# A change to a kernel

A Trainium2 kernel in raw Bass. Each change is traced through the code before it is run; then its result is given, and at the end why.

## The inputs

From the reference program:

~~~python
D_MODEL = 1024
BATCH = 1
SEQ = 256
DEPTH = 2
N_META = 16
HEAD_DIM = 64
N_Q_HEADS = 8
N_KV_HEADS = 2
GROUP = N_Q_HEADS // N_KV_HEADS
ATTN_WIDTH = N_Q_HEADS * HEAD_DIM
KV_WIDTH = N_KV_HEADS * HEAD_DIM
WINDOW = 128
BLOCK = 128
CONV_CH = D_MODEL // 2
CONV_WIDTH = 31
N_BUCKETS = 32
MAX_DISTANCE = 128
D_FF = 2816
N_EXPERTS = 8
TOP_K = 2
D_EXPERT = 1408
N_DENSE = (DEPTH + 1) // 2
N_MOE = DEPTH // 2
ALPHA = (2 * DEPTH) ** 0.25
BETA = (8 * DEPTH) ** -0.25
LN_EPS = 1e-5
Q_END = ATTN_WIDTH
K_END = Q_END + KV_WIDTH
V_END = K_END + KV_WIDTH
GLU_END = V_END + 2 * CONV_CH
GA_END = GLU_END + D_MODEL
GC_END = GA_END + D_MODEL
IN_WIDTH = GC_END
GRID_W = 64
CTX_LEN = 256
N_MIXERS = 2
N_HEADS = 16
HEAD_DIM_2 = D_MODEL // N_HEADS
NA_KH = 8
NA_KW = 16
NA_QCB = NA_KW
NA_KCB = 2 * NA_KW
WA_KV_HEADS = 4
WA_GROUPS = N_HEADS // WA_KV_HEADS
WA_WINDOW = 128
WA_BLOCK = 128
FFN_RES = 0.5
ROPE_BASE = 10000.0
N_MOD = 9
ALPHA_2 = (2 * DEPTH) ** 0.25
NEG_INF = -1e30
def setup_inputs(seed=0):
    out = dict(first_inputs(seed))
    for name, value in second_inputs(seed + 1).items():
        if name != "x":
            out[name + "_2"] = value
    return out
def setup_inputs(seed=0):
    import zlib
    import numpy as np
    out = dict(_drawn_inputs(seed))
    spreads = {}
    factors = {'conv_b': 4.659,
     'conv_ln_g': 14.112,
     'conv_ln_b': 26.286,
     'sinks': 23.664,
     'ctx_2': 121.39,
     'b_mod_2': 7.934,
     'na_rpb_2': 64.0,
     'wa_sinks_2': 143.894,
     'rel_bias': 2.817,
     'c_ctx_2': 3.21}
    for name, (base, spread) in spreads.items():
        noise = np.random.default_rng([zlib.crc32(name.encode()), seed]).standard_normal(out[name].shape)
        drawn = base * np.exp(spread * noise) if base else spread * noise
        out[name] = __import__('jax').numpy.asarray(drawn.astype(out[name].dtype))
    for name, factor in factors.items():
        out[name] = (out[name] * factor).astype(out[name].dtype)
    return out
~~~

## The kernel

This version passes the check below. Parts that the changes do not touch are left out, as marked.

~~~python
import math
from contextlib import ExitStack, nullcontext
import numpy as np
import concourse.bass as bass
import concourse.mybir as mybir
F32 = mybir.dt.float32
F32R = mybir.dt.float32r
U32 = mybir.dt.uint32
ACT = mybir.ActivationFunctionType
ALU = mybir.AluOpType
AX_X = mybir.AxisListType.X
P = 128
D = 1024
KC = D // P
NMETA, SEQ, CTX = 16, 256, 256
# ... lines 16 to 23 left out
D_EXP = 1408
KH = D_EXP // P
DOWN_CUT = 6
N_EXP = 8
CONVC = 512
KCV = CONVC // P
TAPS = 31
# ... lines 31 to 35 left out
PIECES = 2
PIECE_SLOTS = 4
PIECE_W = 1024
AHEAD = 2
BANK_SETS = 4
LAT, CTXT, BOTH = (NMETA, SEQ), (L1, CTX), (NMETA, T2)
FIRST_UPS = 8
W_STEP = 2048
WIN_TILES = [3, 4, 5, 6, 0, 1, 2] + list(range(7, 15))
CONV_FROM, CONV_TAPS = 4, 3
MOD_STEPS = 2 * 9 * D // 256
MOD_PER_EXPERT = MOD_STEPS // N_EXP
# ... lines 48 to 58 left out
V_DW = V_CB + 8
V_BM = V_DW + 2 * KCV * TAPS
V_END = V_BM + 144
# ... lines 62 to 95 left out
class Phase:
    def __init__(self, name, prev, n_iter, kinds, cols, last, steps=None):
        self.steps = steps
        self.name, self.n_iter, self.kinds, self.cols, self.n, self.last = name, n_iter, kinds, cols, len(kinds), last
# ... lines 100 to 110 left out
    def piece(self, i, s, h):
        return self.p0 + PIECES * s + h + i * self.pieces
    def piece_slot(self, s, h):
        return (PIECES * s + h) % PIECE_SLOTS
    def evacs(self, kind, i, s):
        if kind == "d":
            return self.d0 + self.kinds[:s].count("d") + i * self.kinds.count("d")
        return self.a0 + s - self.kinds[:s].count("d") + i * (self.n - self.kinds.count("d"))
# ... lines 119 to 139 left out
        before = self.prev if isinstance(i, int) and i == 0 else self
        follow = before.pieces - 1 - max(x for x in range(before.pieces) if x % PIECE_SLOTS == q)
        return self.piece(i, 0, 0) - follow
    def bank_user(self, i, s):
        if s >= BANK_SETS:
            kind = self.kinds[s - BANK_SETS]
            return kind, self.evacs(kind, i, s - BANK_SETS + 1)
        kind = self.kinds[-1]
        after = self.n - 1 - max(x for x in range(self.n) if x % BANK_SETS == s)
        assert set(self.kinds[self.n - BANK_SETS:]) == {kind}
        return kind, self.evacs(kind, i, 0) - after
def expert_steps(first_ups, sweeps):
    lat_ctx = [LAT, CTXT]
    steps = [("u", 0, k, r) for r in lat_ctx for k in range(first_ups)]
# ... lines 154 to 160 left out
def plan():
    ph = {}
    prev = None
    full, down = [W_STEP] * KH, [D_EXP] * KC
    def add(name, n_iter, kinds, cols=None, steps=None):
        nonlocal prev
# ... lines 167 to 176 stand in the diff
        add(f"wout{i}", 1, "dddd")
# ... lines 178 to 184 stand in the diff
    add_steps("wo0", "d", linear_steps(list(range(4)) * 2, [LAT] * 4 + [CTXT] * 4))
    add_steps("fb0", "d", expert_steps(FIRST_UPS, True))
    add_steps("fa1", "d", expert_steps(FIRST_UPS, True))
    add_steps("waqkv", "a", linear_steps(list(range(6)) + [4, 5], [LAT] * 6 + [CTXT] * 2))
    add("wo1", 1, "dddd")
    add("fb1", 2, "d" * 19, full + down)
    return ph
class HalfNorm:
# ... lines 193 to 196 left out
        self.c0 = (LAT, CTXT)[half][0]
# ... lines 198 to 203 left out
    def base(self, c=0):
# ... lines 205 to 213 left out
def half_norms(ph):
    long = dict(var=3, rstd=3, make={4: (0, 3, 0, 1), 5: (3, 5, 1, 3), 6: (5, 7, 3, 5), 7: (7, 8, 5, 8)})
    up = dict(var=2, rstd=2, make={3: (0, 2, 0, 1), 4: (2, 4, 1, 3), 5: (4, 6, 3, 5), 6: (6, 8, 5, 8)})
    short = dict(var=2, rstd=2, make={2: (0, 2, 0, 1), 3: (2, 8, 1, 8)})
    six = dict(var=2, rstd=2, make={3: (0, 3, 0, 2), 4: (3, 6, 2, 5), 5: (6, 8, 5, 8)})
    last = {n: ph[n].n - KC for n in ("fa0", "fb0", "fa1")}
# ... lines 220 to 223 left out
class Tally:
    def __init__(self, sem):
        self.sem, self.n, self.off = sem, 0, 0
    def inc(self, ins, by=1):
        self.n += by
        ins.then_inc(self.sem, by)
        return ins
    @property
    def value(self):
        return self.n + self.off
def build(nc, ins, out):
    ph = plan()
# ... lines 236 to 242 left out
    with ctx:
        def sb(name, shape, dt=F32, where=None):
            return (where or ctx).enter_context(nc.sbuf_tensor(name, shape, dt))
        def sem(name):
            return ctx.enter_context(nc.semaphore(name))
        RAW = sb("RAW", [P, RAW_SLOTS, W_STEP])
        WH = [sb(f"WH{h}", [P, PIECE_W], F32R) for h in range(PIECE_SLOTS)]
        WL = [sb(f"WL{h}", [P, PIECE_W], F32R) for h in range(PIECE_SLOTS)]
        H = sb("H", [P, KC, TALL])
# ... lines 252 to 258 stand in the diff
        VEC = sb("VEC", [P, V_END])
        MOD = sb("MOD", [P, 2, MOD_STEPS, 2])
        RT = sb("RT", [P, KC, N_EXP])
        CC = sb("CC", [P, KC, 2])
        SCF = sb("SCF", [P, KC, 2])
# ... lines 264 to 276 left out
        MX8 = sb("MX8", [P, 2, 8])
        IX8 = sb("IX8", [P, 2, 8], U32)
        IXF = sb("IXF", [P, 2, 8])
# ... lines 280 to 285 stand in the diff
            HIDH = sb("HIDH", [P, KH, T2], F32R, region)
# ... lines 287 to 294 stand in the diff
            QKV = sb("QKV", [P, 24, T2], where=region)
            NB = sb("NB", [P, 2, 2, SEQ], where=region)
            QS2 = sb("QS2", [P, 2, T2], where=region)
            SB2 = sb("SB2", [P, 4, T2], where=region)
            PT2 = sb("PT2", [P, 2, T2], where=region)
            OS2 = sb("OS2", [P, 4, P], where=region)
        with ExitStack() as region:
# ... lines 302 to 312 left out
            with ExitStack() as sub:
                Q1 = sb("Q1", [P, 6, L1], where=sub)
                B1 = [sb(f"B1_{q}", [P, 8, n], where=sub) for q, n in enumerate((NMETA, NMETA + P, L1))]
            with ExitStack() as sub:
                MIXH = sb("MIXH", [P, KC, L1], F32R, sub)
                MIXL = sb("MIXL", [P, KC, L1], F32R, sub)
        PS = [ctx.enter_context(nc.psum_tensor(f"PS{b}", [P, 512], F32)) for b in range(8)]
# ... lines 320 to 326 stand in the diff
        s_vec = sem("s_vec")
        s_btab = sem("s_btab")
        s_x = sem("s_x")
        s_raw = [sem(f"s_raw{r}") for r in range(RAW_SLOTS)]
        s_hi = sem("s_hi")
        s_lo = sem("s_lo")
# ... lines 333 to 338 stand in the diff
        s_ms = sem("s_ms")
        s_uh = sem("s_uh")
        s_ul = sem("s_ul")
# ... lines 342 to 353 left out
        s_dve = sem("s_dve")
# ... lines 355 to 385 left out
        s_silc = sem("s_silc")
# ... lines 387 to 412 left out
        LN_BASE, base = {}, 0
# ... lines 414 to 420 left out
        SIL_BASE, base = {}, 0
# ... lines 422 to 424 left out
        HID_BASE, base = {}, 0
# ... lines 426 to 485 left out
        def multiplied(eng, p, i, s):
            eng.wait_ge(s_pc, p.piece(i, s, PIECES - 1) + 1)
# ... lines 488 to 492 left out
        def freed(a, it, u, ring):
            base = a.unit0 + it * a.units
# ... lines 495 to 501 left out
        def reach(eng, sm, value):
            if not (isinstance(value, int) and value <= 0):
                eng.wait_ge(sm, value)
        def vec(col, n=1):
            return VEC[:, col:col + n]
        def mod(layer, idx, c, s):
            t = layer * 72 + idx * KC + c
# ... lines 509 to 515 stand in the diff
        def up_number(p, s):
            return sum(t == "u" for t, _, _, _ in p.steps[:s])
        def hid_made(p, s):
            _, e, _, r = p.steps[s]
            return [max(up_number(p, x) for x, (t, e2, k2, r2) in enumerate(p.steps)
                        if t == "u" and e2 == e and k2 == k and r2[0] < r[0] + r[1] and r[0] < r2[0] + r2[1]) + 1 for k in range(KH)]
# ... lines 522 to 524 left out
        def _(sp):
            def load(p, i, s, src):
                if not (p.prev is None and s < RAW_SLOTS):
                    sp.wait_ge(s_lo, p.raw_user(i, s))
                sp.dma_start(RAW[:, s % RAW_SLOTS, 0:p.cols[s]], src).then_inc(s_raw[s % RAW_SLOTS], 16)
            def straight(name, w, k0=0):
# ... lines 531 to 546 stand in the diff
                iterate(sp, p, body)
            def bias_tiles(layer):
                if layer == 0:
                    sp.wait_ge(s_browd, 32)
                sp.wait_ge(s_pc, ph[f"win{layer}"].p0)
# ... lines 552 to 558 left out
            for i in range(DEPTH):
                if i == 0:
                    sp.dma_start(H[:, :, 0:L1], ins["tokens"]).then_inc(s_x, 16)
                for s, t in enumerate(WIN_TILES):
                    load(ph[f"win{i}"], 0, s, ins["w_in"][i][t])
                bias_tiles(i)
                if i == 0:
                    sp.dma_start(H[:, :, L1:TALL], ins["ctx"]).then_inc(s_x, 16)
                straight(f"proj{i}", ins["w_proj"][i])
                straight(f"wout{i}", ins["w_out"][i])
# ... lines 569 to 575 stand in the diff
                    load(p, 0, s, ins["w_gu" if t == "u" else "w_dn"][e0 + e, k])
            for i in range(DEPTH):
                in_steps(f"fa{i}", 2 + N_EXP + 4 * i)
                w, p = (ins["w_wa"], ph["waqkv"]) if i else (ins["w_na"], ph["naqkv"])
                for s, (_, _, k, _) in enumerate(p.steps):
                    load(p, 0, s, w[k])
# ... lines 582 to 586 left out
                if i == 0:
                    a = atts["na"]
                    sp.wait_ge(s_nas, 16 * 64)
                    sp.wait_ge(s_pc, ph["naqkv"].p0)
# ... lines 591 to 600 left out
                else:
                    experts("fb1", 2 + N_EXP + 6)
            sp.wait_ge(s_ln, LN_BASE["2b1"] + KC)
            sp.dma_start(out, H[:, :, NMETA:L1]).then_inc(s_out, 16)
            sp.wait_ge(s_out, 16)
        @block.gpsimd
        def _(pool):
# ... lines 608 to 613 stand in the diff
                for qr in range(4):
                    for h in range(16):
                        src = bass.AP(tensor=rpb_rows.tensor,
# ... lines 617 to 620 left out
            def bias_row_copies(layer):
                if layer == 0:
# ... lines 623 to 625 left out
                    pool.dma_start(bias_rows, bias_row.to_broadcast([8, P, 2 * BW])).then_inc(s_browd, 16)
# ... lines 627 to 631 left out
            def conv(layer, c0, n):
                pool.wait_ge(s_evd, ph[f"win{layer}"].evacs("d", 0, 4))
# ... lines 634 to 636 left out
                def product(w):
                    pool.tensor_scalar(PT1[:, w % 2, 0:n], HPAD[:, c, c0 + w:c0 + w + n],
                                       vec(V_DW + (layer * KCV + c) * TAPS + w), None, ALU.mult).then_inc(s_pcv, 1)
                pool.tensor_scalar(y, HPAD[:, c, c0:c0 + n], vec(V_DW + (layer * KCV + c) * TAPS),
                                   vec(V_CB + 4 * layer + c), ALU.mult, ALU.add).then_inc(s_pcv, 1)
                product(1)
                for w in range(1, TAPS):
                    pool.wait_ge(s_pcv, steps0 + 2 * w)
                    pool.tensor_tensor(y, y, PT1[:, w % 2, 0:n], ALU.add).then_inc(s_pcv, 1)
                    if w + 1 < TAPS:
                        product(w + 1)
            for i in range(DEPTH):
                if i == 1:
                    pool.wait_ge(s_pc, ph["win1"].p0)
# ... lines 651 to 659 left out
                pool.wait_ge(s_eva, ph[f"win{i}"].evacs("a", 0, 7))
                pool.wait_ge(s_zero, i + 1)
                for loop in pairs_of_heads(pool, a, a.inner):
                    with loop as it:
# ... lines 664 to 669 stand in the diff
                    if c >= 4:
                        pool.wait_ge(s_ul, KC * U_IDX[name] + c - 3)
                    for st, (t0, nt) in enumerate(STREAM):
                        if t0 < NMETA + n:
                            last = pool.tensor_scalar(TMP[:, c % 4, t0 - NMETA:t0 - NMETA + nt], H[:, c, t0:t0 + nt],
                                                      mod(layer, idx + 1, c, st), mod(layer, idx, c, st), ALU.mult, ALU.add)
                    last.then_inc(s_um, 1)
            def tables():
                for hn in halves[::2]:
                    t = (hn.layer * 72 + hn.idx * KC) // 2
                    for st in range(2):
                        sh = MOD[:, st, t:t + KC // 2, :].rearrange("p a b -> p (a b)")
                        up = MOD[:, st, t + KC // 2:t + KC, :].rearrange("p a b -> p (a b)")
# ... lines 683 to 686 left out
                for hn in halves[::2]:
# ... lines 688 to 691 left out
                    pool.tensor_scalar(GA[:, hn.table, :], vec(hn.gcol, 2 * KC), ALPHA, None, ALU.mult).then_inc(s_tab, 1)
            def half_sums(hn):
                s1, s2, cols = TMP[:, 0, hn.t], TMP[:, 1, hn.t], slice(hn.c0, hn.c0 + SEQ)
                per = KC - 1
                pool.wait_ge(s_evd, hn.chunk_ready(1))
                pool.tensor_tensor(s1, H[:, 0, cols], H[:, 1, cols], ALU.add).then_inc(s_s1p, 1)
# ... lines 698 to 703 left out
                for c in range(2, KC):
                    pool.wait_ge(s_hsq, hn.base(c + 1))
                    pool.wait_ge(s_s2p, per * hn.q + c - 1)
                    slot, at = hn.square(c)
# ... lines 708 to 762 left out
        def _(pe):
            def piece_product(p, i, s, h, groups, arrives=None):
                pe.wait_ge(s_lo, p.piece(i, s, h) + 1)
                slot = p.piece_slot(s, h)
# ... lines 767 to 769 left out
                for g, x in order:
                    ps, terms, opens, closes = groups[g]
# ... lines 772 to 778 left out
                last.then_inc(s_pc, 1)
            def begin(p, i, s):
                if s >= BANK_SETS or p.n_iter > 1:
                    kind, count = p.bank_user(i, s)
                    pe.wait_ge(s_evd if kind == "d" else s_eva, count)
            def all_evacuated(p):
                if p.a0:
                    pe.wait_ge(s_eva, p.a0)
                if p.d0:
                    pe.wait_ge(s_evd, p.d0)
            def pair_step(p, i, s, xh, xl, u=None):
                begin(p, i, s)
# ... lines 791 to 814 stand in the diff
                p = ph[name]
                all_evacuated(p)
                def body(i):
# ... lines 818 to 833 stand in the diff
                if j == hn.mean:
                    pe.wait_ge(s_s1p, (KC - 1) * (hn.q + 1))
                    pe.matmul(PS[5][:, 0:SEQ], ONES[:, :], TMP[:, 0, hn.t], start=True, stop=True).then_inc(s_hm, 1)
                if j == hn.var:
                    pe.wait_ge(s_s2p, (KC - 1) * (hn.q + 1))
                    pe.matmul(PS[7][:, 0:SEQ], ONES[:, :], TMP[:, 1, hn.t], start=True, stop=True).then_inc(s_hv, 1)
# ... lines 840 to 950 left out
            for i in range(DEPTH):
# ... lines 952 to 962 left out
                for s in range(p.n):
                    if s >= 2:
                        pe.wait_ge(s_evd, p.evacs("d", 0, s - 1))
# ... lines 966 to 974 left out
                if i == 1:
# ... lines 976 to 982 left out
                    for t in range(2):
                        for e in range(N_EXP):
                            last = pe.matmul(PS[4 + e // 2][:, (e % 2) * SEQ + t * P:(e % 2) * SEQ + (t + 1) * P],
# ... lines 986 to 1001 stand in the diff
            in_steps("naqkv")
            pe.wait_ge(s_eva, ph["naqkv"].evacs("a", 1, 0))
            attention("na")
# ... lines 1005 to 1009 left out
            pe.wait_ge(s_eva, ph["waqkv"].evacs("a", 1, 0))
# ... lines 1011 to 1023 left out
        def _(act):
            act.dma_start(VEC[:, :], ins["vectors"]).then_inc(s_vec, 16)
# ... lines 1026 to 1033 left out
            def high(p, i, s, h):
# ... lines 1035 to 1037 left out
                slot = p.piece_slot(s, h)
# ... lines 1039 to 1041 left out
            def ahead(p, i, s, pieces=range(PIECES)):
                later = p.step_ahead(i, s)
                for h in pieces if later else ():
                    high(*later, h)
            def norm(name, src, dst, gcol, c0, n, func=ACT.Identity, u=None):
                b0, cs = LN_BASE[name], (KCV if name.startswith("cv") else KC)
                for c in range(cs):
# ... lines 1049 to 1051 left out
                    act.activation(TMP[:, c % 4, 0:n], src[:, c, c0:c0 + n], ACT.Square).then_inc(s_sq, 1)
# ... lines 1053 to 1062 left out
            def plain_u(name, c0, n, ln):
                def make(c):
                    act.wait_ge(s_ln, LN_BASE[ln] + c + 1)
                    act.activation(UH[:, c, c0:c0 + n], H[:, c, c0:c0 + n], ACT.Copy).then_inc(s_uh, 1)
                return 1, make
            def modulated_u(name, c0, n):
                def make(c):
                    act.wait_ge(s_um, UM_IDX[name] * KC + c + 1)
                    act.activation(UH[:, c, c0:c0 + n], TMP[:, c % 4, 0:n], ACT.Copy).then_inc(s_uh, 1)
                return 2, make
            def scale_h(name, c0, n):
                act.wait_ge(s_ul, KC * (U_IDX[name] + 1))
# ... lines 1075 to 1080 stand in the diff
                    s = 0
                    for k in range(KH):
                        ahead(p, i, s, (0,))
                        multiplied(act, p, i, s)
                        if k >= 2:
                            act.wait_ge(s_hidl, HID_BASE[name] + k - 1 + i * KH)
                        act.activation(SIL[:, k % 2, 0:n], PS[2 * (s % BANK_SETS)][:, 0:n], ACT.Silu).then_inc(s_sil, 1)
                        if k < KH - 1:
                            ahead(p, i, s, (1,))
                        act.wait_ge(s_evd, p.evacs("d", i, s + 1))
                        act.activation(HIDH[:, k, 0:n], HT[:, k % 2, 0:n], ACT.Copy).then_inc(s_hid, 1)
# ... lines 1092 to 1114 stand in the diff
                multiplied(act, p, i, s)
                act.activation(dsts[0], PS[2 * (s % BANK_SETS)][:, 0:n], ACT.Copy, scale=scale)
                act.activation(dsts[1], PS[2 * (s % BANK_SETS) + 1][:, 0:n], ACT.Copy, scale=scale).then_inc(s_eva, 1)
                ahead(p, i, s, (1,))
            def attention(name):
# ... lines 1120 to 1133 left out
                def copy_turned(it, u):
# ... lines 1135 to 1138 left out
                    if nq == P and all(a.vt[j][1] == P for j in tiles):
                        act.activation(a.pt[:, u % 2, 0:len(tiles) * P], PS[3 + u % 2][:, 0:len(tiles) * P],
                                       ACT.Copy).then_inc(s_pt, 1)
# ... lines 1142 to 1189 left out
            for i in range(DEPTH):
                c0, n = (0, L1) if i == 0 else (NMETA, SEQ)
                p = ph[f"win{i}"]
                for s in range(4):
# ... lines 1194 to 1197 left out
                    act.activation(TMP[:, s % 2, 0:L1], PS[2 * (s % BANK_SETS) + 1][:, 0:L1], ACT.Sigmoid).then_inc(s_sil, 1)
# ... lines 1199 to 1201 left out
                for s in range(7, 15):
# ... lines 1203 to 1206 left out
                    last.then_inc(s_eva, 1)
# ... lines 1208 to 1210 left out
                for c in range(KCV):
                    act.wait_ge(s_ln, LN_BASE[f"cv{i}"] + c + 1)
                    act.activation(UH[:, 4 + c, c0:c0 + n], CONV[:, c, c0:c0 + n], ACT.Copy).then_inc(s_mixh, 1)
                p = ph[f"proj{i}"]
                for s in range(4):
                    ahead(p, 0, s)
                    for m in range(2):
                        act.wait_ge(s_mix, KC * i + 2 * s + m + 1)
                        act.activation(MIXH[:, 2 * s + m, c0:c0 + n], TMP[:, 2 + m, 0:n], ACT.Copy).then_inc(s_mixh, 1)
# ... lines 1220 to 1222 left out
                nm = "moe" if i else "ffn"
                norm(f"a{i}", H, H, V_LN1 + 16 * i, c0, n, u=plain_u(nm, c0, n, f"a{i}"))
                scale_h(nm, c0, n)
# ... lines 1226 to 1242 stand in the diff
                cols = slice(hn.c0, hn.c0 + SEQ)
                for c in range(*hn.squares.get(j, (0, 0))):
                    act.wait_ge(s_ctr, hn.base(c + 1))
                    if c >= 4:
                        act.wait_ge(s_s2p, (KC - 1) * hn.q + max(c - 4, 1))
                    slot, at = hn.square(c)
                    act.activation(TMP[:, slot, at], H[:, c, cols], ACT.Square).then_inc(s_hsq, 1)
# ... lines 1250 to 1252 left out
                for c in range(*hn.make.get(j, (0, 0))[0:2]):
                    act.wait_ge(s_hva, hn.base(c + 1))
                    act.activation(UH[:, c, cols], TMP[:, 2 + c % 2, hn.t], ACT.Identity,
                                   bias=AB[:, hn.table, hn.half, 1, c:c + 1]).then_inc(s_uh, 1)
            def in_steps(name, copies=None):
                p = ph[name]
                for s, (t, _, k, (c0, n)) in enumerate(p.steps):
                    if copies:
# ... lines 1261 to 1264 left out
                        act.activation(dsts[1], pair_banks(p, s)[1], ACT.Copy, scale=scale).then_inc(s_eva, 1)
# ... lines 1266 to 1305 left out
        def _(dve):
            own = Tally(s_dve)
# ... lines 1308 to 1321 left out
            def low(p, i, s, h):
                lo, hi = bounds(p, s, h)
                slot = p.piece_slot(s, h)
# ... lines 1325 to 1327 left out
            def ahead(p, i, s, pieces=range(PIECES)):
                later = p.step_ahead(i, s)
                for h in pieces if later else ():
                    low(*later, h)
            def norm(name, src, c0, n, u=None):
                b0, cs = LN_BASE[name], (KCV if name.startswith("cv") else KC)
                dve.wait_ge(s_mean, LN_IDX[name] + 1)
                for c in range(cs):
                    x = src[:, c, c0:c0 + n]
                    dve.tensor_tensor(x, x, PS[0][:, 0:n], ALU.subtract).then_inc(s_xc, 1)
# ... lines 1338 to 1341 left out
                for c in range(cs + lag):
                    if c < cs:
                        x = src[:, c, c0:c0 + n]
                        dve.tensor_tensor(x, x, RSTD[:, 0:n], ALU.mult).then_inc(s_nrm, 1)
                    if c >= lag and make:
                        make(c - lag)
            def low_u(name, c0, n):
                modulated = name in UM_IDX
                def make(c):
                    dve.wait_ge(s_uh, KC * U_IDX[name] + c + 1)
                    full = TMP[:, c % 4, 0:n] if modulated else H[:, c, c0:c0 + n]
                    dve.tensor_tensor(UL[:, c, c0:c0 + n], full, UH[:, c, c0:c0 + n].bitcast(F32),
                                      ALU.subtract).then_inc(s_ul, 1)
                return (3 if modulated else 2), make
            def experts(name, c0, n, gate=None):
                p = ph[name]
                moe = name == "moe"
                dve.wait_ge(s_hs, S_IDX[name] + 1)
                def body(i):
                    s = 0
                    for k in range(KH):
# ... lines 1363 to 1370 stand in the diff
                        dve.wait_ge(s_evd, p.evacs("d", i, s + 1))
                        dve.tensor_tensor(HIDL[:, k, 0:n], HT[:, k % 2, 0:n], HIDH[:, k, 0:n].bitcast(F32),
                                          ALU.subtract).then_inc(s_hidl, 1)
# ... lines 1374 to 1382 stand in the diff
                        elif m == KC - 1:
                            ahead(p, i, s - 1, (0,))
                        multiplied(dve, p, i, s)
                        ps = PS[2 * (s % BANK_SETS)]
                        if m == 0:
                            dve.wait_ge(s_evd, p.evacs("d", i, s))
                        if moe:
# ... lines 1390 to 1392 left out
                            dve.tensor_tensor(x, x, HT[:, m % 2, 0:n], ALU.add).then_inc(s_evd, 1)
                        elif gate is None:
                            x = H[:, m, c0:c0 + n]
                            dve.tensor_tensor(x, x, ps[:, 0:n], ALU.add).then_inc(s_evd, 1)
# ... lines 1397 to 1416 left out
            def attention(name):
# ... lines 1418 to 1421 left out
                def biased(it, u):
# ... lines 1423 to 1427 left out
                    ps = PS[u % 3]
# ... lines 1429 to 1501 left out
            for i in range(DEPTH):
# ... lines 1503 to 1524 left out
                for s in range(4):
                    ahead(p, 0, s, (0,))
                    multiplied(dve, p, 0, s)
                    for m in range(2):
                        c = 2 * s + m
                        ps = [PS[4 * (s % 2) + 2 * m + b][:, 0:n] for b in range(2)]
# ... lines 1531 to 1543 left out
                for s in range(4):
# ... lines 1545 to 1549 left out
                    last.then_inc(s_evd, 1)
# ... lines 1551 to 1553 left out
                if i == 1:
# ... lines 1555 to 1560 left out
                    dve.tensor_tensor(GT[:, :, 0:1], MX8[:, :, 1:2], MX8[:, :, 0:1], ALU.subtract).then_inc(s_gate, 1)
# ... lines 1562 to 1565 left out
                    for t in range(2):
                        for r, oh in enumerate((OH1, OH2)):
                            link(dve.tensor_scalar(oh[:, t, :], CST[:, C_IOTA:C_IOTA + 8], IXF[:, t, r:r + 1],
                                                   GT[:, t, 2 + r:3 + r], ALU.is_equal, ALU.mult))
                    link(dve.tensor_tensor(OH1[:, :, :], OH1[:, :, :], OH2[:, :, :], ALU.add))
                    for t in range(2):
# ... lines 1572 to 1599 stand in the diff
                            dve.tensor_scalar(m, m, *((1.0, None, ALU.add) if idx in (1, 4, 7) else (0.5, None, ALU.mult)))\
                                .then_inc(s_mod, 1)
                    dve.wait_ge(s_mod, 10)
                norm(f"b{i}", H, c0, n, low_u("fa0", NMETA, T2) if i else low_u("win1", 0, L1))
            def half_norm(hn, j):
                cols = slice(hn.c0, hn.c0 + SEQ)
                if j in hn.centre:
                    dve.wait_ge(s_hm, hn.q + 1)
                    for c in range(*hn.centre[j]):
                        x = H[:, c, cols]
                        dve.tensor_tensor(x, x, PS[5][:, 0:SEQ], ALU.subtract).then_inc(s_ctr, 1)
# ... lines 1611 to 1615 left out
                while v < v1 or u < u1:
                    if v < v1 and v < u + 2:
                        if v >= 2:
                            dve.wait_ge(s_ul, hn.u + v - 1)
                        dve.scalar_tensor_tensor(TMP[:, 2 + v % 2, hn.t], H[:, v, cols], AB[:, hn.table, hn.half, 0, v:v + 1],
                                                 RSTD[:, hn.t], ALU.mult, ALU.mult).then_inc(s_hva, 1)
                        v += 1
                    else:
                        dve.wait_ge(s_uh, hn.u + u + 1)
                        dve.scalar_tensor_tensor(UL[:, u, cols], TMP[:, 2 + u % 2, hn.t], AB[:, hn.table, hn.half, 1, u:u + 1],
                                                 UH[:, u, cols].bitcast(F32), ALU.add, ALU.subtract).then_inc(s_ul, 1)
# ... lines 1627 to 1632 left out
            def in_steps(name, gate, residuals):
                p = ph[name]
                for s, (t, _, k, (c0, n)) in enumerate(p.steps):
# ... lines 1636 to 1638 left out
                    ps = PS[2 * (s % BANK_SETS)]
# ... lines 1640 to 1715 left out
    both = np.stack([g, u], 2).reshape(e, KC, P, 2, KH, P)
# ... lines 1717 to 1780 left out
def kernel(**inputs):
# ... lines 1782 to 1785 left out
    ins = {k: nc.dram_tensor(f"in_{k}", a.shape, F32, kind="ExternalInput").ap() for k, a in arrays.items()}
# ... lines 1787 to 1791 left out
~~~

## The check

Each version is built for the chip and then run in the instruction-level simulator with its race detector on. The run must end, and the outputs must be finite and agree with the reference within bounds. A version can fail by a data race, a semaphore race, a deadlock, NaN or inf, wrong values, a read of memory that it has not written, or a refusal by the build. The simulator fills memory that was never written with NaN and refuses most reads of bytes that still belong to an earlier tile.

## Change 1, to the kernel above

~~~diff
--- before.py
+++ after.py
@@ -167,10 +167,6 @@
         prev = ph[name] = Phase(name, prev, n_iter, kinds, cols or [W_STEP] * len(kinds), name == "fb1", steps)
     def add_steps(name, kind, steps):
         add(name, 1, kind * len(steps), [W_STEP if t == "u" else D_EXP for t, _, _, _ in steps], steps)
-    moe_kinds, moe_cols = "", []
-    for k in range(KH):
-        moe_kinds += "d" + ("a" if k < MOD_PER_EXPERT else "")
-        moe_cols += [W_STEP] * (2 if k < MOD_PER_EXPERT else 1)
     for i in range(2):
         add(f"win{i}", 1, "dddd" + "aaa" + "a" * 8)
         add(f"proj{i}", 1, "dddd")
@@ -178,7 +174,7 @@
         if i == 0:
             add("ffn", 2, "d" * 19, full + down)
         else:
-            add("moe", N_EXP, moe_kinds + "d" * 8, moe_cols + down)
+            add("moe", N_EXP, "d" * 19, full + down)
     eight = list(range(8))
     add_steps("fa0", "d", expert_steps(0, True))
     add_steps("naqkv", "a", linear_steps(eight * 2 + list(range(8, 12)), [LAT] * 8 + [CTXT] * 8 + [BOTH] * 4))
@@ -252,7 +248,7 @@
         UH = sb("UH", [P, KC, TALL], F32R)
         UL = sb("UL", [P, KC, TALL], F32R)
         TMP = sb("TMP", [P, 4, T2])
-        MLD = TMP[0:MOD_STEPS, 0:2, :].rearrange("p a (b n) -> p (a b) n", b=2)
+        MLD = TMP[0:MOD_STEPS, :, :].rearrange("p a (b n) -> p (a b) n", b=2)
         STD = sb("STD", [P, T2])
         RSTD = sb("RSTD", [P, T2])
         CST = sb("CST", [P, C_END])
@@ -280,6 +276,7 @@
         OH1 = sb("OH1", [P, 2, 8])
         OH2 = sb("OH2", [P, 2, 8])
         GT = sb("GT", [P, 2, 4])
+        FREE = sb("FREE", [P, 2])
         AB = sb("AB", [P, 4, 2, 2, KC])
         GA = sb("GA", [P, 4, 2 * KC])
         with ExitStack() as region:
@@ -287,8 +284,8 @@
             HIDL = sb("HIDL", [P, KH, T2], F32R, region)
             SILHT = sb("SILHT", [P, 4, T2], where=region)
             CB = sb("CB", [P, N_EXP, SEQ], where=region)
-            SC4 = sb("SC4", [P, KC, 32, 4], F32R, region)
-            MROW = sb("MROW", [4, 2, 256], where=region)
+            MROW = sb("MROW", [P, 2, 256], where=region)
+            MRAW = sb("MRAW", [P, 2, W_STEP // 2], where=region)
         SIL, HT = SILHT[:, 0:2, :], SILHT[:, 2:4, :]
         CBB = SILHT[:, :, :].rearrange("p a b -> p (a b)").rearrange("p (t e c) -> p t e c", t=2, e=N_EXP)
         with ExitStack() as region:
@@ -320,7 +317,7 @@
         bias_row = nc.dram_tensor("bias_row", (8, 1, 2 * BW), F32, kind="Internal").ap()
         bias_rows = nc.dram_tensor("bias_rows", (8, P, 2 * BW), F32, kind="Internal").ap()
         rpb_rows = nc.dram_tensor("rpb_rows", (64, RPB_LEN), F32, kind="Internal").ap()
-        mod_rows = nc.dram_tensor("mod_rows", (4, MOD_STEPS, 256), F32, kind="Internal").ap()
+        mod_rows = nc.dram_tensor("mod_rows", (4, 2, MOD_STEPS, 256), F32, kind="Internal").ap()
         na_bias = nc.dram_tensor("na_bias", (8, 2, 64, 2, 2, SEQ), F32, kind="Internal").ap()
         IDENT = CST[:, C_ID:C_ID + P]
         s_const = sem("s_const")
@@ -333,6 +330,9 @@
         s_pc = sem("s_pc")
         s_mr = [sem(f"s_mr{b}") for b in range(2)]
         s_mrl = sem("s_mrl")
+        s_mw = [sem(f"s_mw{b}") for b in range(2)]
+        s_mpc = sem("s_mpc")
+        s_mev = sem("s_mev")
         s_mrt = sem("s_mrt")
         s_eva = sem("s_eva")
         s_evd = sem("s_evd")
@@ -509,7 +509,7 @@
             return MOD[:, s, t // 2, t % 2:t % 2 + 1]
         STREAM = [(NMETA, SEQ), (L1, CTX)]
         def pair_banks(p, s):
-            b, (c0, n) = 2 * (s % BANK_SETS), p.steps[s][3]
+            b, n = 2 * (s % BANK_SETS), p.steps[s][3][1] if p.steps else SEQ
             return [PS[b][:, 0:n], PS[b][:, n:2 * n] if n == SEQ else PS[b + 1][:, 0:n]]
         def streams_of(r):
             return [(st, t0, nt) for st, (t0, nt) in enumerate(STREAM) if r[0] <= t0 < r[0] + r[1]]
@@ -531,16 +531,13 @@
                 p = ph[name]
                 for s in range(p.n):
                     load(p, 0, s, w[k0 + s])
-            def experts(name, e0, with_mod=False):
+            def experts(name, e0):
                 p = ph[name]
                 def body(i):
                     s = 0
                     for k in range(KH):
                         load(p, i, s, ins["w_gu"][i + e0, k])
                         s += 1
-                        if with_mod and k < MOD_PER_EXPERT:
-                            load(p, i, s, ins["w_mod"][i * MOD_PER_EXPERT + k])
-                            s += 1
                     for m in range(KC):
                         load(p, i, s, ins["w_dn"][i + e0, m])
                         s += 1
@@ -569,7 +566,7 @@
                 if i == 0:
                     experts("ffn", 0)
                 else:
-                    experts("moe", 2, True)
+                    experts("moe", 2)
             def in_steps(name, e0):
                 p = ph[name]
                 for s, (t, e, k, _) in enumerate(p.steps):
@@ -608,6 +605,8 @@
             pool.memset(ONES[:, :], 1.0 / D).then_inc(s_ms, 1)
             pool.memset(ONESC[:, :], 1.0 / CONVC).then_inc(s_ms, 1)
             pool.memset(EPST[:, :], EPS).then_inc(s_ms, 1)
+            pool.memset(FREE[:, 0:1], 0.0).then_inc(s_mpc, 2)
+            pool.memset(FREE[:, 1:2], 0.0).then_inc(s_mev, 2)
             def window_bias():
                 pool.dma_start(rpb_rows, ins["na_rpb"].to_broadcast([64, RPB_LEN])).then_inc(s_rpb, 16)
                 pool.wait_ge(s_rpb, 16)
@@ -664,6 +663,13 @@
                         for half in range(2):
                             stage_queries(a, it, half, Q1, 0, L1)
             window_bias()
+            pool.wait_ge(s_pc, ph["moe"].p0)
+            with pool.Fori(0, N_EXP) as i:
+                for k in range(MOD_PER_EXPERT):
+                    for b in range(2):
+                        pool.wait_ge(s_mpc, i * (2 * MOD_PER_EXPERT) + 2 * k + b + 1)
+                        pool.dma_start(MRAW[:, b, :], ins["w_mod"][i * MOD_PER_EXPERT + k][:, b * 1024:(b + 1) * 1024])\
+                            .then_inc(s_mw[b], 16)
             def modulate(name, ln, layer, idx, n):
                 for c in range(KC):
                     pool.wait_ge(s_ln, LN_BASE[ln] + c + 1)
@@ -791,24 +797,22 @@
                 for h in range(PIECES):
                     groups = []
                     for j in range(2):
-                        if p.steps:
-                            ps, shared = pair_banks(p, s)[j], p.steps[s][3][1] == SEQ
+                        if p.steps or p.name == "moe":
+                            ps, shared = pair_banks(p, s)[j], not p.steps or p.steps[s][3][1] == SEQ
                         else:
                             ps, shared = PS[2 * (s % BANK_SETS) + j][:, 0:xh(0).shape[1]], False
                         groups.append((ps, [(x * 256 + j * P, xh(4 * h + x), xl(4 * h + x)) for x in range(4)],
                                        h == 0 and not (shared and j), h == 1 and not (shared and j == 0)))
                     piece_product(p, i, s, h, groups, None if u is None else (s_ul, [KC * u + 4 * h + x + 1 for x in range(4)]))
-            def mod_step(p, i, s):
-                begin(p, i, s)
-                for h in range(PIECES):
-                    pe.wait_ge(s_lo, p.piece(i, s, h) + 1)
-                    slot = p.piece_slot(s, h)
-                    for x in range(4):
-                        for w in (WH, WL):
-                            last = pe.matmul(PS[2 * (s % BANK_SETS)][:, 0:256], SC4[:, 4 * h + x, :, :].rearrange("p a b -> p (a b)"),
-                                             w[slot][:, x * 256:(x + 1) * 256], start=(h == 0 and x == 0 and w is WH),
-                                             stop=(h == 1 and x == 3 and w is WL))
-                    last.then_inc(s_pc, 1)
+            def mod_half(i, s):
+                k, b = divmod(s, 2)
+                if b == 0:
+                    pe.wait_ge(s_mev, i * MOD_PER_EXPERT + max(k + 1, 2))
+                pe.wait_ge(s_mw[b], (i * MOD_PER_EXPERT + k + 1) * 16)
+                for g in range(4):
+                    last = pe.matmul(PS[1 + 2 * (k % 2)][32 * g:32 * g + 2, 0:256], SCF[:, 4 * b + g, :],
+                                     MRAW[:, b, g * 256:(g + 1) * 256], start=b == 0, stop=b == 1)
+                last.then_inc(s_mpc, 1)
             def chunks(t, c0, n):
                 return lambda k: t[:, k, c0:c0 + n]
             def experts(name, c0, n):
@@ -818,16 +822,17 @@
                     s = 0
                     for k in range(KH):
                         pair_step(p, i, s, chunks(UH, c0, n), chunks(UL, c0, n), U_IDX[name] if k == 0 else None)
+                        if name == "moe":
+                            mod_half(i, s)
                         s += 1
-                        if p.kinds[s] == "a":
-                            mod_step(p, i, s)
-                            s += 1
                     for m in range(KC):
                         begin(p, i, s)
                         for h, ks in enumerate((range(DOWN_CUT), range(DOWN_CUT, KH))):
                             terms = [((k - ks[0]) * P, HIDH[:, k, 0:n], HIDL[:, k, 0:n]) for k in ks]
                             made = (s_hidl, [HID_BASE[name] + k + 1 + i * KH for k in ks]) if m == 0 else None
                             piece_product(p, i, s, h, [(PS[2 * (s % BANK_SETS)][:, 0:n], terms, h == 0, h == 1)], made)
+                        if name == "moe" and s < 2 * MOD_PER_EXPERT:
+                            mod_half(i, s)
                         s += 1
                 iterate(pe, p, body)
             def half_sum(hn, j):
@@ -986,16 +991,18 @@
                                              CBB[:, t, e, :], IDENT, start=True, stop=True)
                     last.then_inc(s_cbp, 1)
                     pe.wait_ge(s_cb, 4)
-                    pe.wait_ge(s_silc, 3)
+                    pe.wait_ge(s_silc, 1)
                 experts("moe" if i else "ffn", c0, n)
                 nm = "moe" if i else "ffn"
                 if i == 1:
                     pe.wait_ge(s_mrl, 16)
                     pe.wait_ge(s_evd, ph["fa0"].d0)
                     for j in range(2):
-                        for r in range(4):
-                            last = pe.transpose(PS[3 + j][:, r * MOD_STEPS:(r + 1) * MOD_STEPS],
-                                                MLD[:, r, j * P:(j + 1) * P], IDENT[0:MOD_STEPS, 0:MOD_STEPS])
+                        for g in range(4):
+                            for st in range(2):
+                                last = pe.transpose(PS[2 + 2 * (g // 2) + j][:, (2 * (g % 2) + st) * MOD_STEPS:
+                                                                             (2 * (g % 2) + st + 1) * MOD_STEPS],
+                                                    MLD[:, 2 * g + st, j * P:(j + 1) * P], IDENT[0:MOD_STEPS, 0:MOD_STEPS])
                     last.then_inc(s_mrt, 1)
                 norm(f"b{i}", H, ONES, c0, n, s_evd, lambda c: ph[nm].evacs("d", ph[nm].n_iter, 0) - KC + c + 1)
             in_steps("fa0")
@@ -1075,6 +1082,15 @@
                 if name == "moe":
                     act.wait_ge(s_rt, 1)
                 act.mul(H[:, :, c0:c0 + n], H[:, :, c0:c0 + n], ALPHA).then_inc(s_hs, 1)
+            def mod_out(i, k):
+                act.wait_ge(s_mpc, i * (2 * MOD_PER_EXPERT) + 2 * k + 4)
+                if k >= 2:
+                    act.wait_ge(s_mr[k % 2], (i * len(range(k % 2, MOD_PER_EXPERT, 2)) + k // 2) * 64)
+                act.activation(MROW[:, k % 2, :], PS[1 + 2 * (k % 2)][:, 0:256], ACT.Copy).then_inc(s_mev, 1)
+                act.wait_ge(s_mev, i * MOD_PER_EXPERT + k + 3)
+                for g in range(4):
+                    act.dma_start(mod_rows[g, :, i * MOD_PER_EXPERT + k, :], MROW[32 * g:32 * g + 2, k % 2, :])\
+                        .then_inc(s_mr[k % 2], 16)
             def experts(name, n):
                 p = ph[name]
                 def body(i):
@@ -1092,23 +1108,16 @@
                         if k == KH - 1:
                             ahead(p, i, s, (1,))
                         s += 1
-                        if p.kinds[s] == "a":
-                            ahead(p, i, s, (0,))
-                            multiplied(act, p, i, s)
-                            uses = len(range(k % 2, MOD_PER_EXPERT, 2))
-                            if k >= 2:
-                                act.wait_ge(s_mr[k % 2], (i * uses + k // 2) * 16)
-                            act.activation(MROW[:, k % 2, :], PS[2 * (s % BANK_SETS)][0:4, 0:256], ACT.Copy).then_inc(s_eva, 1)
-                            act.wait_ge(s_eva, p.evacs("a", i, s + 1))
-                            act.dma_start(mod_rows[:, i * MOD_PER_EXPERT + k, :], MROW[:, k % 2, :]).then_inc(s_mr[k % 2], 16)
-                            ahead(p, i, s, (1,))
-                            s += 1
+                        if name == "moe" and k % 2 == 0 and k:
+                            mod_out(i, k // 2 - 1)
                     for m in range(KC):
                         ahead(p, i, s)
+                        if name == "moe" and s % 2 == 0:
+                            mod_out(i, s // 2 - 1)
                         s += 1
-                    if "a" in p.kinds:
+                    if name == "moe":
                         for b in range(2):
-                            act.wait_ge(s_mr[b], (i + 1) * 16 * len(range(b, MOD_PER_EXPERT, 2)))
+                            act.wait_ge(s_mr[b], (i + 1) * 64 * len(range(b, MOD_PER_EXPERT, 2)))
                 iterate(act, p, body)
             def copy_step(p, i, s, dsts, n, scale=1.0):
                 ahead(p, i, s, (0,))
@@ -1226,17 +1235,13 @@
                 if i == 1:
                     act.wait_ge(s_gate, 1)
                     act.activation(GT[:, :, 1:2], GT[:, :, 0:1], ACT.Exp).then_inc(s_gexp, 1)
-                    act.wait_ge(s_silc, 1)
-                    for k in range(KC):
-                        last = act.activation(SC4[:, k, :, 0:2], SCF[:, k:k + 1, :].to_broadcast([P, 32, 2]), ACT.Copy)
-                    last.then_inc(s_silc, 1)
                     act.wait_ge(s_cbp, 1)
                     for b in range(4):
                         act.activation(CB[:, 2 * b:2 * b + 2, :].rearrange("p a t -> p (a t)"), PS[4 + b][:, :],
                                        ACT.Copy).then_inc(s_cb, 1)
                 experts(nm, n)
                 if i == 1:
-                    act.dma_start(MLD[:, :, :], mod_rows.rearrange("r t n -> t r n")).then_inc(s_mrl, 16)
+                    act.dma_start(MLD[:, :, :], mod_rows.rearrange("g r t n -> t (g r) n")).then_inc(s_mrl, 16)
                 norm(f"b{i}", H, H, V_LN2 + 16 * i, c0, n,
                      u=modulated_u("fa0", NMETA, T2) if i else plain_u("win1", 0, L1, "b0"))
             def half_norm(hn, j):
@@ -1363,8 +1368,8 @@
                         ahead(p, i, s, (0,))
                         multiplied(dve, p, i, s)
                         dve.wait_ge(s_sil, SIL_BASE[name] + k + 1 + i * KH)
-                        dve.tensor_tensor(HT[:, k % 2, 0:n], SIL[:, k % 2, 0:n], PS[2 * (s % BANK_SETS) + 1][:, 0:n],
-                                          ALU.mult).then_inc(s_evd, 1)
+                        up = pair_banks(p, s)[1] if moe else PS[2 * (s % BANK_SETS) + 1][:, 0:n]
+                        dve.tensor_tensor(HT[:, k % 2, 0:n], SIL[:, k % 2, 0:n], up, ALU.mult).then_inc(s_evd, 1)
                         if k < KH - 1:
                             ahead(p, i, s, (1,))
                         dve.wait_ge(s_hid, HID_BASE[name] + k + 1 + i * KH)
@@ -1374,9 +1379,6 @@
                         if k == KH - 1:
                             ahead(p, i, s, (1,))
                         s += 1
-                        if p.kinds[s] == "a":
-                            ahead(p, i, s)
-                            s += 1
                     for m in range(KC):
                         if m < KC - 2:
                             ahead(p, i, s, (0,))
@@ -1572,28 +1574,19 @@
                         last = dve.tensor_copy(CBB[:, t, :, :], OH1[:, t, :].rearrange("p (e a) -> p e a", a=1)
                                                .to_broadcast([P, N_EXP, P]))
                     last.then_inc(s_gate, 1)
-                    dve.wait_ge(s_silc, 2)
-                    for k in range(KC):
-                        last = dve.tensor_tensor(SC4[:, k, :, 2:4], SCF[:, k:k + 1, :].to_broadcast([P, 32, 2]),
-                                                 SC4[:, k, :, 0:2].bitcast(F32), ALU.subtract)
-                    last.then_inc(s_silc, 1)
                     dve.wait_ge(s_cb, 4)
                 experts(nm, c0, n)
                 dve.wait_ge(s_evd, ph[nm].evacs("d", ph[nm].n_iter, 0))
                 if i == 1:
                     dve.wait_ge(s_mrt, 1)
-                    for st in range(2):
-                        for j in range(2):
-                            turned = PS[3 + j]
-                            own.inc(dve.tensor_tensor(MOD[:, st, :, j], turned[:, st * MOD_STEPS:(st + 1) * MOD_STEPS],
-                                                      VEC[:, V_BM + j:V_BM + 2 * MOD_STEPS:2], ALU.add))
-                    dve.wait_ge(s_dve, own.value)
-                    for st in range(2):
-                        for j in range(2):
-                            turned = PS[3 + j]
-                            own.inc(dve.tensor_tensor(MOD[:, st, :, j], MOD[:, st, :, j],
-                                                      turned[:, (2 + st) * MOD_STEPS:(3 + st) * MOD_STEPS], ALU.add))
-                    dve.wait_ge(s_dve, own.value)
+                    for g in range(4):
+                        for st in range(2):
+                            for j in range(2):
+                                turned = PS[2 + 2 * (g // 2) + j][:, (2 * (g % 2) + st) * MOD_STEPS:
+                                                                  (2 * (g % 2) + st + 1) * MOD_STEPS]
+                                base = MOD[:, st, :, j] if g else VEC[:, V_BM + j:V_BM + 2 * MOD_STEPS:2]
+                                own.inc(dve.tensor_tensor(MOD[:, st, :, j], turned, base, ALU.add))
+                        dve.wait_ge(s_dve, own.value)
                     for l in range(2):
                         for idx in (1, 4, 7, 2, 8):
                             m = MOD[:, :, l * 36 + idx * 4:l * 36 + idx * 4 + 4, :]
~~~

### Trace

1. Hunks in diff order.
 - plan: `moe` goes from 28 steps to 19, all "d".
 - `MLD`: now covers all four TMP slots, [72, 8, 256].
 - `FREE` added. `SC4` removed, `MROW` [P,2,256], `MRAW` [P,2,1024] added in region 1.
 - `mod_rows` becomes (4,2,72,256). Semaphores `s_mw[2]`, `s_mpc`, `s_mev` added.
 - `pair_banks` accepts a phase without steps. SP loses the w_mod loads.
 - Pool: two memsets with +2, and a loop of 8x9x2 DMAs into `MRAW`.
 - PE: moe up pairs share one bank, `mod_half` writes banks 1 and 3, transposes write banks 2..5, the `s_silc` wait is 1.
 - ACT: `mod_out`, four DMAs per k, SC4 fill removed, MLD load reshaped.
 - DVE: `up` operand, SC4 work removed, MOD sum over g.

2. Space. Region 1 was HIDH 22528 + HIDL 22528 + SILHT 8192 + CB 8192 + SC4 4096 + MROW 2048 = 67584 B. Without SC4 and with MRAW 8192 it is 71680 B. The region holding QKV is 49152+4096+4096+8192+4096+2048 = 71680 B. Overlaid regions count by their maximum, so region 1 adds nothing. Only FREE's 8 bytes (plus padding) are new, and MROW keeps its per-partition size.

3. Do the half-steps cover every k? `mod_half(i, s)` runs for s=0..10 in the up loop and s=11..17 in the down loop (`s < 2 * MOD_PER_EXPERT` = 18). That gives k=0..8, b=0,1. ACT calls `mod_out` at k=2,4,6,8,10 for outputs 0..4, and at s=12,14,16,18 for outputs 5..8. All nine are made once.

4. `s_mpc`, base 2 from the memset. With H=18i+2k+b, Pool waits for H+1 before refilling MRAW[b]. The previous user of that slot is half H-2, whose completion makes the count 2+(H-1)=H+1. First trips: H=0 waits 1, H=1 waits 2, H=2 waits 3, the last H=143 waits 144. ACT waits 18i+2k+4, which is base 2 plus 2k+2 halves. Can PE's increments stand in for the memset's? PE's first half needs `s_mw`, which needs Pool past its first wait, which only the memset can satisfy. The order is fixed.

5. `s_mev`, base 2. PE at b=0 waits 9i+max(k+1,2). At k=2 it waits 9i+3, output 0 done, and output 0 was the last reader of bank 1. At k=8 it waits 9i+9, output 6. At k=0 of the next expert it waits 9(i+1)+2, every earlier output. ACT's own wait 9i+k+3 is base 2 plus k+1 outputs, so the MROW write is complete before the DMA. ACT's first increment follows PE's wait on the base, so no ambiguous count arises.

6. Can PE and ACT wait in a circle? PE's half 4 needs output 0, which ACT issues after up step 2 and which needs halves 0 and 1. Half 12 needs output 4, issued after step 10, needing half 9. Half 16 needs output 6, issued at s=14 after `ahead` to step 16, which needs the WH slots of step 14; PE runs step 14 before half 14. Output 8 at s=18 needs half 17, which PE issues before step 18. Next expert's half 0 needs output 8, for which ACT needs nothing that PE does in that expert. Pool depends only on PE halves two back. No cycle.

7. DMA counts. `s_mw[b]` reaches 16(9i+k+1) with one transfer in flight per b, the next gated by PE. The Trainium skill page "DMA: Bandwidth & Descriptors" asks for the full count and warns about two in flight on one semaphore; here only full totals are waited on. `s_mr`: four DMAs give 64. At k=2 the wait is (5i+1)*64, at k=7 it is (4i+3)*64, and the end waits are 320(i+1) and 256(i+1). Each equals everything issued on that semaphore.

8. First write of MRAW over an overlaid region: Pool waits `s_pc` >= `ph["moe"].p0`, so wout1's last matmul is done. The MIXH and MIXL writers precede those matmuls. The declarations at lines 302 to 312 are left out; the printed uses of CONV and Q1 feed proj or attention, both before wout1. Later QKV writers follow naqkv matmuls, behind PE's last MRAW read and ACT's `s_mr` waits.

9. Bank sharing. `pair_banks` gives columns 0:256 and 256:512 of banks 0,2,4,6. `opens` is true only for j=0 and `closes` only for j=1. The page "PSUM — Partial Sum Buffer" says one first_mm clears the bank's bits and the second group on disjoint columns overwrites, if j=0 goes first. The order lines 767 to 769 are left out, but step phases use the same flags. ACT and DVE read one bank: DVE waits `s_sil` before reading `up`, and PE reuses the bank after `s_evd`. No collision.

10. `mod_half` arithmetic: chunk 4b+g goes to partitions 32g:32g+2, start at b=0, stop at b=1. Four quadrants, so the clears are independent, and start partitions 0/32/64/96 are legal. Operands SCF and MRAW are both fp32. MRAW columns b*1024+g*256 match the old h/x layout. Banks 1 and 3 are in no moe pair; their earlier users precede `s_ul` for step 0.

11. ACT reads `PS[1 + 2 * (k % 2)][:, 0:256]` on 128 partitions, though matmuls write eight. Are the rest unwritten? ffn wrote banks 1 and 3 across 128 partitions and 272 columns, and clearing bits keeps data. They are finite, and only rows 32g:32g+2 leave MROW.

12. Tail. MLD covers TMP slots 2,3 too; those were last used by the mix and norm a1, consumed before moe. The load view `t (g r) n` is [72,8,256], matching. Transposes take columns up to 4*72=288 in banks 2..5, after `s_mrl` and `fa0.d0`. Norm b1's mean uses PS[0]; its squares overwrite TMP only after DVE's centring, which follows `s_mrt` and the MOD adds. Each add has one PSUM input, index 2g+st agrees, and `s_dve` is waited between g rounds, so four partial sums plus bias are formed.

13. Removed waits: `s_silc` >= 1 still guards SCF for PE. Evacuation counts and piece numbers derive from kinds; 19 steps over several iterations is ffn's form, and `follow` accounts for the restart at slot 0 after 38 pieces. The bank_user assertion sees only "d".

14. Nothing found leads to a failure. The riskiest new access is the MRAW refill from Pool, closed by `s_mpc` >= H+1; next is the full-partition read of banks 1 and 3, closed by ffn's earlier writes. The forecast is a pass, with residual risk in left-out lines.

Verdict before the run: it passes the check (chance of passing: 82 in 100).

### Result

The version passed the check. It also gave the right result on a Trainium2 chip.

## Why change 1 passed

A near version failed with a data race:

~~~text
PsumBankConflict: PSUM bank conflict (core 0): PE WRITE(PS1) and the earlier Activation READ(PS1) both use PSUM bank 1, partitions 0-31, and nothing orders them: the earlier instruction is Activation instruction #713 and engine PE is only synchronized with Activation instructions through #710.
Prior Instruction I-20887 : ACT Activation wait:S[s_mr0]>=R[Activation_tmp_20884] out=[dt.float32@MROW_set:[[512, 128], [1, 256]]] in=[dt.float32@PS1_set:[[512, 128], [1, 256]], 0, 1, 0] func=ActivationFunctionType.Copy  update:S[s_mev]++1
[cut]
~~~

From that version to this one:

~~~diff
--- before.py
+++ after.py
@@ -808,5 +808,5 @@
                 k, b = divmod(s, 2)
                 if b == 0:
-                    pe.wait_ge(s_mev, i * MOD_PER_EXPERT + k + 1)
+                    pe.wait_ge(s_mev, i * MOD_PER_EXPERT + max(k + 1, 2))
                 pe.wait_ge(s_mw[b], (i * MOD_PER_EXPERT + k + 1) * 16)
                 for g in range(4):
~~~

The weak place is the turn from one expert to the next, where PE rewrites bank 1. `MOD_PER_EXPERT` is 9, an odd count, so output 8 and the next expert's output 0 both use `PS[1 + 2 * (k % 2)]` = `PS[1]`. `FREE` gives `s_mev` a base of 2, so after all outputs of expert i-1 it reads 9i+2.

The near version waited for `i * MOD_PER_EXPERT + k + 1`, which at k=0 is 9i+1. Output 7 already meets that, so PE's first matmul could overwrite bank 1 while ACT still copied output 8. The message names PE's write and an Activation read of `PS1` that PE was not synchronized with. That read feeds `MROW` after a wait on `s_mr0`, so k is even and at least 2; output 8 is the likely one.

`max(k + 1, 2)` changes the wait only at k=0, to 9i+2. For k=1 the old value, 9i+2, already covers output 7, the last reader of bank 3. For k>=2, 9i+k+1 means output k-2 is complete.

The deciding rule is in the code's counts and the message. The Trainium skill's PSUM page also says that two engines on one bank and quadrant at once collide on the chip.

The trace in hindsight. The forecast was right. Step 5 decided it: it counted the base of 2 and found that the next expert's k=0 waits for 9(i+1)+2, so every earlier output is done. That is exactly the wait the near version lacked. Step 14 ranks the `MRAW` refill first, though the near run broke at the bank reuse that step 5 had closed. Steps 8, 9 and 13 leaned partly on left-out lines: the overlaid region's declarations, the order of the groups, and the start of the function whose printed end computes `follow`. The pass in the simulator settles those doubts for the checker, and the correct chip result supports them for the run made there.

To carry over. When a two-bank rotation restarts at k=0 in each trip of a loop with an odd number of uses, recount the semaphore wait at the trip boundary, initial credit included, against the last reader of the bank actually reused.
